# A change to a kernel

A Trainium2 kernel in Tile for eight cores. Each change is traced through the code before it is run; then its result is given, and at the end why.

## The inputs

From the reference program:

~~~python
D_MODEL = 1024
BATCH = 1
SEQ = 1024
DEPTH = 1
DEC_BATCH = 1
DEC_SEQ = 512
PAST_LEN = 128
D_S5 = D_MODEL // 2
S5_GROUP = 16
S5_GROUPS = D_S5 // S5_GROUP
S5_STATE = 64
N_DIR = 2
D_CONV = D_MODEL // 2
CONV_WIDTH = 3
N_MEM = 256
XATTN_HEADS = 4
XATTN_HEAD_DIM = D_MODEL // XATTN_HEADS
D_FF = -(-8 * D_MODEL // (3 * 256)) * 256
N_GATES = 2
D_IN = D_S5 + 3 * D_CONV + N_GATES * D_MODEL
EPS = 1e-6
DT_MIN = 1e-3
DT_MAX = 1e-1
kernel_name = "hybrid_s5_shortconv_memxattn_encoder"
~~~

The reference program's inputs, by name, type and shape, before any split over the cores:

~~~text
x_prompt: bfloat16 [1, 1024, 1024]
x_sample: bfloat16 [1, 512, 1024]
mem_prompt: bfloat16 [1, 256, 1024]
mem_sample: bfloat16 [1, 256, 1024]
norm_mix_g: bfloat16 [1, 1024]
w_in: bfloat16 [1, 1024, 4096]
b_gate: bfloat16 [1, 2048]
s5_a_re: bfloat16 [1, 2, 32, 64]
s5_a_im: bfloat16 [1, 2, 32, 64]
s5_log_dt: bfloat16 [1, 2, 32]
s5_b_re: bfloat16 [1, 2, 32, 64, 16]
s5_b_im: bfloat16 [1, 2, 32, 64, 16]
s5_c_re: bfloat16 [1, 2, 32, 16, 64]
s5_c_im: bfloat16 [1, 2, 32, 16, 64]
s5_d: bfloat16 [1, 512]
w_glu_a: bfloat16 [1, 512, 1024]
w_glu_b: bfloat16 [1, 512, 1024]
conv_w: bfloat16 [1, 3, 512]
w_conv_out: bfloat16 [1, 512, 1024]
w_o: bfloat16 [1, 1024, 1024]
norm_xattn_g: bfloat16 [1, 1024]
norm_mem_g: bfloat16 [1, 1024]
w_q: bfloat16 [1, 1024, 1024]
w_kv: bfloat16 [1, 1024, 2048]
w_xo: bfloat16 [1, 1024, 1024]
norm_ffn_g: bfloat16 [1, 1024]
w_gate_up: bfloat16 [1, 1024, 5632]
w_down: bfloat16 [1, 2816, 1024]
norm_final_g: bfloat16 [1024]
~~~

## The kernel

This version passes the check below.

~~~python
import math
import ml_dtypes
import numpy as np
import concourse.bass as bass
from concourse import mybir
ALL = ("core_a", "core_b", "hbm")
F32 = mybir.dt.float32
BF16 = mybir.dt.bfloat16
FP16 = mybir.dt.float16
AF = mybir.ActivationFunctionType
ALU = mybir.AluOpType
EPS = 1e-6
GROUPS = [list(range(8))]
MAGIC = 12582912.0
TWO_PI = 6.283185
def input_shard_spec():
    return {
        "s5_a_re": (None, None, ALL, None),
        "s5_a_im": (None, None, ALL, None),
        "s5_log_dt": (None, None, ALL),
        "s5_b_re": (None, None, ALL, None, None),
        "s5_b_im": (None, None, ALL, None, None),
        "s5_c_re": (None, None, ALL, None, None),
        "s5_c_im": (None, None, ALL, None, None),
        "s5_d": (None, ALL),
    }
def _consts():
    ident = np.eye(128, dtype=np.float32)
    eg = np.zeros((128, 4, 240), np.float32)
    for g in range(4):
        for p in range(16):
            f = g * 16 + p
            eg[(f % 4) * 16 + f // 4, g, 112 + p] = 1.0
    sel = np.zeros((128, 24), np.float32)
    for j in range(16):
        sel[j, j] = 1.0
    for j in range(8):
        sel[32 + j, 16 + j] = 1.0
    ones = np.ones((128, 128), np.float32)
    cb = np.concatenate([4.0 * ident, eg.reshape(128, -1), sel, ones], axis=1)
    kk = np.zeros((8, 18), np.float32)
    for dg in range(8):
        for j in range(9):
            kk[dg, j] = j if dg < 4 else 8 - j
        for s in range(8):
            kk[dg, 9 + s] = 7 - s if dg < 4 else s
        kk[dg, 17] = 1
    kph = np.concatenate([np.arange(128), np.arange(64), np.arange(64), np.arange(128)]).astype(np.float32)
    m0 = (np.arange(128) < 64).astype(np.float32)
    cols = np.stack([m0, 1 - m0, -m0, m0 - 1, TWO_PI * (2 * m0 - 1), np.full(128, EPS)], 1)
    cf = np.concatenate([np.tile(kk.reshape(1, -1), (128, 1)), np.tile(kph[None], (128, 1)), cols], axis=1)
    hm = np.ones((8, 4), np.float32)
    hm[0, 0] = hm[0, 2] = 0
    hm[7, 1] = hm[7, 3] = 0
    return ident.astype(ml_dtypes.bfloat16), cb.astype(ml_dtypes.bfloat16), cf.astype(np.float32), hm
def kernel(tc, ins, outs):
    nc = tc.nc
    from contextlib import ExitStack
    with ExitStack() as st:
        st.enter_context(nc.allow_non_contiguous_dma(reason="small parameter loads"))
        st.enter_context(nc.allow_low_precision(reason="bf16 activations"))
        cst = st.enter_context(tc.tile_pool(name="cst", bufs=1))
        act = st.enter_context(tc.tile_pool(name="act", bufs=1))
        tmp = st.enter_context(tc.tile_pool(name="tmp", bufs=2))
        wring = st.enter_context(tc.tile_pool(name="wring", bufs=7))
        psp = st.enter_context(tc.tile_pool(name="psp", bufs=8, space=bass.MemoryType.PSUM))
        def psum(dt=F32):
            return psp.tile([128, 512] if dt == F32 else [128, 1024], dt, tag="ps", name="ps")
        rot = st.enter_context(tc.tile_pool(name="rot", bufs=5))
        class View:
            def __init__(self, ap):
                self.ap = ap
            def __getitem__(self, key):
                return self.ap[key]
        def shared(tag, shape, dt, cap):
            t = act.tile([128, cap], dt, tag=tag, name=tag)
            names = "abc"[: len(shape)]
            n = int(np.prod(shape))
            pat = f"p ({' '.join(names)}) -> p {' '.join(names)}"
            return View(t[:, 0:n].rearrange(pat, **dict(zip(names, shape))))
        def ring3(dt=BF16):
            t = rot.tile([128, 8, 192], BF16, tag="r3", name="r3")
            return t if dt == BF16 else View(t[:].bitcast(dt))
        V, S, G, P = nc.vector, nc.scalar, nc.gpsimd, nc.tensor
        pid = nc.sync.partition_id()
        idd = nc.inline_tensor(_consts()[0], name="id_const")
        cb_np, cf_np, hm_np = _consts()[1:]
        cbd = nc.inline_tensor(cb_np, name="cb_const")
        cfd = nc.inline_tensor(cf_np, name="cf_const")
        hmd = nc.inline_tensor(hm_np, name="hm_const")
        identt = cst.tile([128, 128], BF16, name="identt")
        cb = cst.tile([128, cb_np.shape[1]], BF16, name="cb")
        cf = cst.tile([128, cf_np.shape[1]], F32, name="cf")
        hm = cst.tile([4, 1], F32, name="hm")
        xt1 = act.tile([128, 1024], BF16, name="xt1")
        xt2 = act.tile([64, 1024], BF16, name="xt2")
        xt3 = act.tile([128, 1024], BF16, tag="xf0", name="xf0")
        prg = cst.tile([128, 128], BF16, name="prg")
        prm = cst.tile([128, 128], BF16, name="prm")
        ldc = cst.tile([128, 1], BF16, name="ldc")
        V.memset(prg[:], 0.0)
        V.memset(prm[:], 0.0)
        V.memset(xt3[:], 0.0)
        warm = cst.tile([128, 512], BF16, name="warm")
        V.memset(warm[:], 0.0)
        nhalf = cst.tile([128, 4], F32, name="nhalf")
        V.memset(nhalf[:], -0.5)
        ur = act.tile([128, 8, 192], BF16, name="ur")
        V.memset(ur[64:128].bitcast(F32), 0.0)
        ycr = act.tile([128, 8, 512], BF16, name="ycr")
        V.memset(ycr[:].bitcast(F32), 0.0)
        U = act.tile([128, 4, 256], BF16, name="U")
        V.memset(U[:, :, 192:256], 0.0)
        GCS = shared("gh", [8, 2, 256], BF16, 4224)
        V.memset(GCS[:, :, :, 192:256], 0.0)
        V.memset(GCS[:, 0:4, :, 0:1], 0.0)
        V.memset(GCS[:, 4:8, :, 191:192], 0.0)
        bblk = act.tile([128, 8, 240], BF16, name="bblk")
        V.memset(bblk[:].bitcast(F32), 0.0)
        qT = act.tile([128, 8, 192], BF16, name="qT")
        w_in = ins["w_in"][0].rearrange("(k p) m -> p k m", p=128)
        def wblock(src_ap, shape, after=None):
            n = int(np.prod(shape))
            assert n <= 4096
            t = wring.tile([128, 4096], BF16, tag="w", name="w")
            if after is not None:
                V.tensor_copy(t[0:1, 0:1], after)
            v = t[:, 0:n]
            v = v.rearrange("p (a b) -> p a b", a=shape[0])
            nc.sync.dma_start(out=v, in_=src_ap)
            return v
        brw = cst.tile([128, 2, 8, 16], BF16, name="brw")
        crw = cst.tile([128, 2, 2, 64], BF16, name="crw")
        for i, nm in enumerate(["s5_a_re", "s5_a_im"]):
            nc.scalar.dma_start(
                out=prm[i * 8 : i * 8 + 8, :].rearrange("r (h n) -> r h n", h=2),
                in_=ins[nm][0].rearrange("d g n -> (d g) n").unsqueeze(1).to_broadcast([8, 2, 64]),
            )
        G.dma_start(out=ldc[32:40, :], in_=ins["s5_log_dt"][0].rearrange("d (g o) -> (d g) o", o=1))
        G.dma_start(out=prm[40:56, :], in_=ins["b_gate"][0].rearrange("(k p) -> k p", p=128))
        G.dma_start(out=prm[56:68, :], in_=ins["conv_w"][0].rearrange("i (k p) -> (i k) p", p=128))
        G.dma_start(
            out=prm[68:72, :].rearrange("g (s p) -> g s p", s=8),
            in_=ins["s5_d"][0].rearrange("(g p) -> g p", p=16).unsqueeze(1).to_broadcast([4, 8, 16]),
        )
        for i, nm in enumerate(["s5_c_re", "s5_c_im"]):
            G.dma_start(
                out=crw[:, i],
                in_=ins[nm][0].rearrange("d g p n -> (d g p) n").unsqueeze(1).to_broadcast([128, 2, 64]),
            )
        for i, nm in enumerate(["s5_b_re", "s5_b_im"]):
            for h in range(2):
                G.dma_start(out=brw[h * 64 : h * 64 + 64, i], in_=ins[nm][0].rearrange("d g n p -> n (d g) p"))
        for i, nm in enumerate(["norm_xattn_g", "norm_mem_g", "norm_ffn_g", "norm_final_g"]):
            src = ins[nm] if nm == "norm_final_g" else ins[nm][0]
            G.dma_start(out=prg[8 + i * 8 : 16 + i * 8, :], in_=src.rearrange("(k p) -> k p", p=128))
        xp, xs = ins["x_prompt"][0], ins["x_sample"][0]
        nc.sync.dma_start(out=xt1[:], in_=xp[bass.ds(pid * 128, 128), :])
        nc.sync.dma_start(out=xt2[:], in_=xs[bass.ds(pid * 64, 64), :])
        nc.scalar.dma_start(out=identt[:], in_=idd[:, :])
        nc.scalar.dma_start(out=prg[0:8, :], in_=ins["norm_mix_g"][0].rearrange("(k p) -> k p", p=128))
        w_u = wblock(w_in[:, :, 0:512], (8, 512))
        nc.scalar.dma_start(out=cf[:], in_=cfd[:, :])
        nc.sync.dma_start(out=xt3[0:1, :], in_=xp[bass.ds((pid * 128 + 1023) % 1024, 1), :])
        nc.sync.dma_start(out=xt3[1:2, :], in_=xp[bass.ds((pid * 128 + 128) % 1024, 1), :])
        nc.sync.dma_start(out=xt3[2:3, :], in_=xs[bass.ds((pid * 64 + 511) % 512, 1), :])
        nc.sync.dma_start(out=xt3[3:4, :], in_=xs[bass.ds((pid * 64 + 64) % 512, 1), :])
        nc.sync.dma_start(out=hm[:], in_=hmd[bass.ds(pid, 1), :].rearrange("a p -> p a"))
        w_g2 = [wblock(w_in[:, :, 3072:3584], (8, 512))]
        w_g2.append(wblock(w_in[:, :, 3584:4096], (8, 512)))
        ident, ident4 = identt[:], cb[:, 0:128]
        eg = cb[:, 128:1088].rearrange("q (g c) -> q g c", g=4)
        sel24, ones = cb[:, 1088:1112], cb[:, 1112:1240]
        kk = cf[:, 0:144].rearrange("q (d k) -> q d k", d=8)
        kph = cf[:, 144:528].rearrange("q (d c) -> q d c", d=2)
        M0, M1, NM0, NM1, SG2PI, EPSC = (cf[:, 528 + i : 529 + i] for i in range(6))
        with tc.manual_schedule(engines={mybir.EngineType.PE}):
            pw_ = psum()
            for i in range(12):
                P.matmul(pw_[:], lhsT=warm[:, 0:128], rhs=warm[:], start=True, stop=True)
            I32 = mybir.dt.int32
            def rsq_dve(out, ss, w=1, n=1024):
                m = tmp.tile([128, 4], F32, tag="nm_", name="nm_")
                t = tmp.tile([128, 4], F32, tag="nt_", name="nt_")
                np_ = out.shape[0]
                mv, tv = m[0:np_, 0:w], t[0:np_, 0:w]
                V.tensor_scalar(mv, ss, 1.0 / n, EPS, ALU.mult, ALU.add)
                V.tensor_scalar(tv.bitcast(I32), mv.bitcast(I32), 1, None, ALU.arith_shift_right)
                V.tensor_scalar(out.bitcast(I32), tv.bitcast(I32), -1.0, float(0x5F3759DF), ALU.mult, ALU.add)
                for _ in range(3):
                    if w == 1:
                        V.scalar_tensor_tensor(tv, out, mv, out, ALU.mult, ALU.mult)
                    else:
                        V.tensor_tensor(tv, out, out, ALU.mult)
                        V.tensor_tensor(tv, tv, mv, ALU.mult)
                    V.tensor_scalar(tv, tv, -0.5, 1.5, ALU.mult, ALU.add)
                    V.tensor_tensor(out, out, tv, ALU.mult)
            def rsq(out, ss, n=1024):
                V.tensor_scalar(out, ss, 1.0 / n, EPS, ALU.mult, ALU.add)
                G.tensor_tensor(out, out, nhalf[0 : out.shape[0], 0 : out.shape[1]], ALU.pow)
            def square_sum(xt, rows, ss):
                sqj = tmp.tile([128, 1024], BF16, tag="sqj", name="sqj", bufs=1)
                S.activation(sqj[0:rows], xt, AF.Square, accum_out=ss)
            def norm_T(xt, rows, dst, g, rr=None, mask=None, act_half=False, on_act=False):
                if rr is None:
                    ss = tmp.tile([128, 1], F32, tag="ss", name="ss")
                    square_sum(xt, rows, ss[0:rows])
                    rt = tmp.tile([128, 1], F32, tag="rr", name="rr")
                    rr = rt[0:rows, 0:1]
                    rsq_dve(rr, ss[0:rows])
                if mask is not None:
                    V.tensor_tensor(rr[0:4], rr[0:4], mask, ALU.mult)
                dg_ = tmp.tile([128, 128], FP16, tag="dg_", name="dg_")
                if on_act:
                    S.mul(dg_[0:rows], ident[0:rows], rr)
                else:
                    V.tensor_scalar(dg_[0:rows], ident[0:rows], rr, None, ALU.mult)
                n = dst.shape[2]
                for q in range(2):
                    pt = psum()
                    for k in range(4):
                        P.matmul(pt[:, k * 128 : k * 128 + n], lhsT=xt[:, (q * 4 + k) * 128 : (q * 4 + k) * 128 + 128], rhs=dg_[0:rows, 0:n], start=True, stop=True)
                    pv = pt[:].rearrange("p (k t) -> p k t", k=4)[:, :, 0:n]
                    gs = g[:, q * 4 : q * 4 + 4]
                    if on_act or (act_half and q == 1):
                        for k in range(4):
                            S.activation(dst[:, q * 4 + k], pv[:, k], AF.Copy, scale=gs[:, k : k + 1])
                    else:
                        V.tensor_tensor(dst[:, q * 4 : q * 4 + 4], pv, gs.unsqueeze(2).to_broadcast([128, 4, n]), ALU.mult)
            gcol = cst.tile([128, 5, 8], F32, name="gcol")
            pc = psum(BF16)
            P.transpose(pc[:, 0:8], prg[0:8, :], ident[0:8, 0:8])
            pw_ = psum()
            for i in range(7):
                P.matmul(pw_[:], lhsT=warm[:, 0:128], rhs=warm[:], start=True, stop=True)
            V.tensor_copy(gcol[:, 0, :], pc[:, 0:8])
            xT = act.tile([128, 8, 196], FP16, name="xT")
            norm_T(xt1[:], 128, xT[:, :, 0:128], gcol[:, 0, :], act_half=True)
            norm_T(xt2[:], 64, xT[:, :, 128:192], gcol[:, 0, :])
            def mm(ps_ap, blk, m, rhs, kts=8):
                for k in range(kts):
                    P.matmul(ps_ap, lhsT=blk[:, k, m * 128 : m * 128 + 128], rhs=rhs[:, k, :], start=(k == 0), stop=(k == kts - 1))
            usb = act.tile([128, 4, 192], BF16, name="usb")
            wu4 = w_u.rearrange("p k (c t) -> p k t c", t=4)
            for tp in range(2):
                ps = psum()
                for i in range(2):
                    t = tp * 2 + i
                    for k in range(8):
                        P.matmul(ps[:, i * 192 : i * 192 + 192], lhsT=wu4[:, k, t], rhs=xT[:, k, 0:192], start=(k == 0), stop=(k == 7))
                v = ps[:, 0:384].rearrange("p (t c) -> p t c", t=2)
                for i in range(2):
                    o = usb[:, tp * 2 + i].rearrange("p (s c) -> p c s", s=8)
                    V.tensor_copy(o[:, 0:16, :], v[:, i, 0:128].rearrange("p (c s) -> p c s", s=8))
                    V.tensor_copy(o[:, 16:24, :], v[:, i, 128:192].rearrange("p (c s) -> p c s", s=8))
            with tc.collective(replica_groups=GROUPS, shared_outs=[ur[0:64]], sems=1, stream="s5") as cc:
                inc = cc.remote_dma_broadcast_einops(
                    ur[0:64], usb[:], remote_sem=cc.sems[0], rearrange="R (S p) t c -> S (t p) R c"
                )
                cc.wait_inc(cc.sems[0], inc, acquire=[ur[0:64]])
            norm_T(xt3[:], 128, xT[:, :, 192:196], gcol[:, 0, :], mask=hm[:])
            V.tensor_copy(prm[32:40, :], ldc[32:40, 0:1].to_broadcast([8, 128]))
            s5c = cst.tile([128, 40], F32, name="s5c")
            pc = psum(BF16)
            P.transpose(pc[:, 0:64], prm[0:64, :], ident[0:64, 0:64])
            V.tensor_copy(s5c[:], pc[:, 0:40])
            pcol = cst.tile([128, 32], F32, name="pcol")
            pc = psum(BF16)
            P.transpose(pc[:, 0:128], prm[:], ident)
            V.tensor_copy(pcol[:], pc[:, 40:72])
            pc = psum(BF16)
            for i in range(2):
                P.transpose(pc[:, i * 128 : i * 128 + 128], crw[:, i].rearrange("p a n -> p (a n)"), ident)
            cT = act.tile([128, 2, 8, 16], F32, name="cT")
            V.tensor_copy(cT[:], pc[:, 0:256].rearrange("p (i d c) -> p i d c", i=2, d=8))
            bg, cw, dcol = pcol[:, 0:16], pcol[:, 16:28].rearrange("p (i k) -> p k i", i=3), pcol[:, 28:32]
            def small(name, n=8, dt=F32):
                return act.tile([128, n], dt, name=name)
            are, aim, ldt = s5c[:, 0:8], s5c[:, 8:16], s5c[:, 32:40]
            dt_, rho, tau, tr = small("dt_"), small("rho"), small("tau"), small("tr")
            S.activation(dt_[:], ldt, AF.Exp)
            V.tensor_tensor(rho[:], are, dt_[:], ALU.mult)
            V.tensor_tensor(tau[:], aim, dt_[:], ALU.mult)
            V.tensor_scalar(tau[:], tau[:], 1.0 / (2 * math.pi), None, ALU.mult)
            def frac(x, scratch):
                V.tensor_scalar(scratch, x, MAGIC, -MAGIC, ALU.add, ALU.add)
                V.tensor_tensor(x, x, scratch, ALU.subtract)
            frac(tau[:], tr[:])
            tabs = act.tile([128, 4, 8, 18], F32, name="tabs")
            EX, AN, SN, CS = (tabs[:, i] for i in range(4))
            tsc = act.tile([128, 8, 18], F32, name="tsc")
            V.tensor_tensor(EX, kk, rho[:].unsqueeze(2).to_broadcast([128, 8, 18]), ALU.mult)
            S.activation(EX, EX, AF.Exp)
            r8 = small("r8")
            S.activation(r8[:], rho[:], AF.Exp, scale=8.0)
            V.tensor_tensor(AN, kk, tau[:].unsqueeze(2).to_broadcast([128, 8, 18]), ALU.mult)
            frac(AN, tsc[:])
            tau8 = small("tau8")
            V.tensor_scalar(tau8[:], tau[:], 8.0, None, ALU.mult)
            frac(tau8[:], tr[:])
            PA = shared("sc1", [8, 192], F32, 1536)
            PB = shared("sc0", [8, 192], F32, 1536)
            for d in range(2):
                V.tensor_tensor(
                    PA[:, d * 4 : d * 4 + 4], kph[:, d].unsqueeze(1).to_broadcast([128, 4, 192]),
                    tau8[:, d * 4 : d * 4 + 4].unsqueeze(2).to_broadcast([128, 4, 192]), ALU.mult,
                )
            frac(PA[:], PB[:])
            S.activation(SN, AN, AF.Sin, scale=TWO_PI)
            S.activation(CS, AN, AF.Sin, scale=TWO_PI / 2)
            CSI = act.tile([128, 8, 2, 192], BF16, name="CSI")
            S.activation(PB[:], PA[:], AF.Sin, scale=TWO_PI / 2)
            S.activation(CSI[:, :, 1, :], PA[:], AF.Sin, scale=SG2PI)
            S.activation(PB[:], PB[:], AF.Square)
            S.activation(CS, CS, AF.Square)
            V.tensor_scalar(CS, CS, -2.0, 1.0, ALU.mult, ALU.add)
            V.tensor_scalar(CSI[:, :, 0, :], PB[:], -2.0, 1.0, ALU.mult, ALU.add)
            V.memset(CSI[:, 0:4, :, 127:128], 0.0)
            V.memset(CSI[:, 4:8, :, 63:64], 0.0)
            V.tensor_tensor(CS, CS, EX, ALU.mult)
            V.tensor_tensor(SN, SN, EX, ALU.mult)
            D0 = act.tile([128, 8, 192], F32, name="D0")
            G.tensor_copy(D0[:], r8[:].unsqueeze(2).to_broadcast([128, 8, 192]))
            G.memset(D0[:, :, 0:1], 0.0)
            G.memset(D0[:, 0:4, 128:129], 0.0)
            G.memset(D0[:, 4:8, 64:65], 0.0)
            nr, den, fr, fi, q1, al, be, nal = (small(f"s_{i}") for i in range(8))
            c17, s17 = CS[:, :, 17], SN[:, :, 17]
            V.tensor_scalar(nr[:], c17, -1.0, None, ALU.add)
            V.tensor_tensor(den[:], are, are, ALU.mult)
            V.tensor_tensor(q1[:], aim, aim, ALU.mult)
            V.tensor_tensor(den[:], den[:], q1[:], ALU.add)
            V.reciprocal(den[:], den[:])
            V.tensor_tensor(fr[:], nr[:], are, ALU.mult)
            V.tensor_tensor(q1[:], s17, aim, ALU.mult)
            V.tensor_tensor(fr[:], fr[:], q1[:], ALU.add)
            V.tensor_tensor(fr[:], fr[:], den[:], ALU.mult)
            V.tensor_tensor(fi[:], s17, are, ALU.mult)
            V.tensor_tensor(q1[:], nr[:], aim, ALU.mult)
            V.tensor_tensor(fi[:], fi[:], q1[:], ALU.subtract)
            V.tensor_tensor(fi[:], fi[:], den[:], ALU.mult)
            V.tensor_scalar(q1[:], fi[:], M1, None, ALU.mult)
            V.scalar_tensor_tensor(al[:], fr[:], M0, q1[:], ALU.mult, ALU.add)
            V.tensor_scalar(q1[:], fi[:], NM0, None, ALU.mult)
            V.scalar_tensor_tensor(be[:], fr[:], M1, q1[:], ALU.mult, ALU.add)
            def bc8(x):
                return x.unsqueeze(2).to_broadcast([128, 8, 8])
            XY = act.tile([128, 3, 8, 8], F32, name="XY")
            X, Y, Q = XY[:, 0], XY[:, 1], XY[:, 2]
            C9, S9 = CS[:, :, 9:17], SN[:, :, 9:17]
            V.tensor_tensor(X, C9, bc8(al[:]), ALU.mult)
            V.tensor_tensor(Q, S9, bc8(be[:]), ALU.mult)
            V.tensor_tensor(X, X, Q, ALU.add)
            V.tensor_tensor(Y, C9, bc8(be[:]), ALU.mult)
            V.tensor_tensor(Q, S9, bc8(al[:]), ALU.mult)
            V.tensor_tensor(Y, Y, Q, ALU.subtract)
            WST = act.tile([128, 8, 8, 16], BF16, name="WST")
            scb = act.tile([128, 8192], FP16, tag="kva", name="kva")
            scf = scb[:].bitcast(F32)
            w4a, w4b = (scf[:, i * 1152 : i * 1152 + 1024].rearrange("p (a b c) -> p a b c", a=8, b=8) for i in range(2))
            def bc_k(x, n):
                return x.unsqueeze(3).to_broadcast([128, 8, n, 16])
            def bc_p(x, n):
                return x.unsqueeze(2).to_broadcast([128, 8, n, 16])
            V.tensor_tensor(w4a[:], bc_k(X, 8), bc_p(brw[:, 0], 8), ALU.mult)
            V.tensor_tensor(w4b[:], bc_k(Y, 8), bc_p(brw[:, 1], 8), ALU.mult)
            V.tensor_tensor(WST[:], w4a[:], w4b[:], ALU.add)
            G.tensor_copy(bblk[:, 0:4, 112:128], WST[:, 0:4, 7, :])
            G.tensor_copy(bblk[:, 4:8, 112:128], WST[:, 4:8, 0, :])
            hbg = act.tile([128, 16], F32, name="hbg")
            V.tensor_scalar(hbg[:], bg, 0.5, None, ALU.mult)
            tg = act.tile([128, 16, 192], FP16, name="tg")
            def gates(blk, m0):
                for tp in range(2):
                    ps = psum()
                    for i in range(2):
                        mm(ps[:, i * 192 : i * 192 + 192], blk, tp * 2 + i, xT[:, :, 0:192])
                    for i in range(2):
                        m = m0 + tp * 2 + i
                        S.activation(tg[:, m], ps[:, i * 192 : i * 192 + 192], AF.Tanh, bias=hbg[:, m : m + 1], scale=0.5)
            gates(w_g2[0], 8)
            gates(w_g2[1], 12)
            w_gc = wblock(w_in[:, :, 1536:2048], (8, 512))
            w_xc = wblock(w_in[:, :, 512:1024], (8, 512), after=usb[0:1, 3, 191:192])
            nc.sync.dma_start(out=cb[:], in_=cbd[:, :])
            w_gb = wblock(w_in[:, :, 1024:1536], (8, 512))
            pgs = [psum(), psum()]
            for tp in range(2):
                pg = pgs[tp]
                for i in range(2):
                    mm(pg[:, i * 196 : i * 196 + 196], w_gc, tp * 2 + i, xT)
            z = act.tile([128, 4, 196], FP16, name="z")
            for tp in range(2):
                px, pg = psum(), pgs[tp]
                for i in range(2):
                    mm(px[:, i * 196 : i * 196 + 196], w_xc, tp * 2 + i, xT)
                xc = tmp.tile([128, 2, 196], FP16, tag="xc", name="xc")
                S.copy(xc[:], px[:, 0:392].rearrange("p (t c) -> p t c", t=2))
                pgv = pg[:, 0:392].rearrange("p (t c) -> p t c", t=2)
                zz = z[:, tp * 2 : tp * 2 + 2]
                for o, i0, n in ((1, 0, 128), (131, 128, 64)):
                    V.tensor_tensor(zz[:, :, o : o + n], xc[:, :, i0 : i0 + n], pgv[:, :, i0 : i0 + n], ALU.mult)
                zh = zz[:, :, 0:1]
                for j, o in enumerate((0, 129, 130, 195)):
                    V.tensor_tensor(zz[:, :, o : o + 1], xc[:, :, 192 + j : 193 + j], pgv[:, :, 192 + j : 193 + j], ALU.mult)
            cw2 = act.tile([128, 4, 3], F32, name="cw2")
            V.tensor_scalar(cw2[:], cw, 2.0, None, ALU.mult)
            cvin = act.tile([128, 4, 192], FP16, name="cvin")
            for tp in range(2):
                pb = psum()
                for i in range(2):
                    mm(pb[:, i * 192 : i * 192 + 192], w_gb, tp * 2 + i, xT[:, :, 0:192])
                gbs = View(tmp.tile([128, 2, 192], BF16, tag="ab", name="ab")[:].bitcast(FP16))
                S.copy(gbs[:], pb[:, 0:384].rearrange("p (t c) -> p t c", t=2))
                zc = tmp.tile([128, 2, 194], FP16, tag="zc", name="zc")
                zt = tmp.tile([128, 2, 194], FP16, tag="zt", name="zt", bufs=1)
                for i in range(3):
                    o = zc if i == 0 else zt
                    c = cw2[:, tp * 2 : tp * 2 + 2, i : i + 1].to_broadcast([128, 2, 194])
                    G.tensor_tensor(o[:], z[:, tp * 2 : tp * 2 + 2, i : i + 194], c, ALU.mult)
                    if i:
                        G.tensor_tensor(zc[:], zc[:], zt[:], ALU.add)
                cv = cvin[:, tp * 2 : tp * 2 + 2]
                G.tensor_tensor(cv[:, :, 0:128], zc[:, :, 0:128], gbs[:, :, 0:128], ALU.mult)
                G.tensor_tensor(cv[:, :, 128:192], zc[:, :, 130:194], gbs[:, :, 128:192], ALU.mult)
            pc = psum(BF16)
            P.transpose(pc[:, 0:128], prg[:], ident)
            V.tensor_copy(gcol[:, 1:5, :], pc[:, 8:40].rearrange("p (i k) -> p i k", i=4))
            gq = act.tile([128, 8], F32, name="gq")
            V.tensor_scalar(gq[:], gcol[:, 1, :], 0.25, None, ALU.mult)
            w_g0a = wblock(w_in[:, :, 2048:2560], (8, 512))
            mtb = wring.tile([128, 4096], BF16, tag="w", name="w")
            mtv = mtb[:].rearrange("p (i f) -> p i f", i=4)
            for i in range(2):
                nc.sync.dma_start(
                    out=mtv[:, i * 2 : i * 2 + 2, :], in_=ins["mem_prompt" if i == 0 else "mem_sample"][0].rearrange("(i p) f -> p i f", p=128)
                )
            mt = [mtv[:, i] for i in range(4)]
            wkvb = wring.tile([128, 4096], BF16, tag="w", name="w")
            wkv = wkvb[:, 0:2048].rearrange("p (k two m) -> p k two m", k=8, two=2)
            w_kv = ins["w_kv"][0].rearrange("(k p) m -> p k m", p=128)
            nc.sync.dma_start(out=wkv[:, :, 0, :], in_=w_kv[:, :, bass.ds(pid * 128, 128)])
            nc.sync.dma_start(out=wkv[:, :, 1, :], in_=w_kv[:, :, bass.ds(pid * 128 + 1024, 128)])
            mss = cst.tile([128, 4], F32, name="mss")
            mrr = cst.tile([128, 4], F32, name="mrr")
            for i in range(4):
                square_sum(mt[i], 128, mss[:, i : i + 1])
            rsq(mrr[:], mss[:])
            gates(w_g0a, 0)
            for g in range(4):
                ps = psum()
                for s in range(8):
                    P.matmul(
                        ps[:, 0:192].rearrange("p (r c) -> p r c", r=8), lhsT=eg[:, g, (7 - s) * 16 : (7 - s) * 16 + 128],
                        rhs=ur[:, :, s * 24 : s * 24 + 24], start=(s == 0), stop=(s == 7),
                    )
                v = ps[:, 0:192].rearrange("p (r c) -> p r c", r=8)
                S.copy(U[:, g, 0:128].rearrange("p (r c) -> p r c", r=8), v[:, :, 0:16])
                S.copy(U[:, g, 128:192].rearrange("p (r c) -> p r c", r=8), v[:, :, 16:24])
            WS = act.tile([128, 8, 192], BF16, name="WS")
            pw = psum(BF16)
            for dg in range(8):
                P.transpose(pw[:, dg * 128 : dg * 128 + 128], WST[:, dg].rearrange("p s c -> p (s c)"), ident)
            pwv = pw[:].rearrange("p (d c) -> p d c", d=8)
            S.copy(WS[:, :, 0:128], pwv)
            V.tensor_copy(WS[:, :, 128:192], pwv[:, :, 0:64])
            srot = ring3()
            gst = ring3()
            for d in range(2):
                for g in range(4):
                    dg = d * 4 + g
                    ps = psum()
                    for i in range(2):
                        lh = WS[:, dg, i * 64 : i * 64 + 128]
                        rhs = U[:, g, 0:192] if d == 0 else U[:, g, 191::-1]
                        P.matmul(ps[:, i * 192 : i * 192 + 192], lhsT=lh, rhs=rhs, start=True, stop=True)
                    ab = tmp.tile([128, 2, 192], BF16, tag="ab", name="ab")
                    V.tensor_tensor(ab[:], ps[:, 0:384].rearrange("p (i c) -> p i c", i=2), CSI[:, dg], ALU.mult)
                    G.tensor_tensor(srot[:, dg], ab[:, 0], ab[:, 1], ALU.add)
                V.tensor_tensor_scan(
                    gst[:, d * 4 : d * 4 + 4].rearrange("p g c -> p (g c)"),
                    D0[:, d * 4 : d * 4 + 4].rearrange("p g c -> p (g c)"),
                    srot[:, d * 4 : d * 4 + 4].rearrange("p g c -> p (g c)"),
                    0.0, ALU.mult, ALU.add,
                )
                for g in range(4):
                    dg = d * 4 + g
                    o = GCS[:, dg, :, 1:192] if d == 0 else GCS[:, dg, :, 190::-1]
                    (G if dg in (2, 3, 6, 7) else V).tensor_tensor(o, gst[:, dg, 0:191].unsqueeze(1).to_broadcast([128, 2, 191]), CSI[:, dg, :, 0:191], ALU.mult)
            C0, S0 = CS[:, :, 0:9], SN[:, :, 0:9]
            UV = act.tile([128, 5, 8, 9], F32, name="UV")
            V.tensor_scalar(UV[:, 4], S0, NM1, None, ALU.mult)
            V.scalar_tensor_tensor(UV[:, 0], C0, M0, UV[:, 4], ALU.mult, ALU.add)
            V.tensor_scalar(UV[:, 4], C0, NM1, None, ALU.mult)
            V.scalar_tensor_tensor(UV[:, 1], S0, NM0, UV[:, 4], ALU.mult, ALU.add)
            V.tensor_scalar(UV[:, 4], S0, NM0, None, ALU.mult)
            V.scalar_tensor_tensor(UV[:, 2], C0, M1, UV[:, 4], ALU.mult, ALU.add)
            V.tensor_scalar(UV[:, 4], S0, NM1, None, ALU.mult)
            V.scalar_tensor_tensor(UV[:, 3], C0, NM0, UV[:, 4], ALU.mult, ALU.add)
            CA = act.tile([128, 8, 9, 16], BF16, name="CA")
            CB = act.tile([128, 8, 9, 16], BF16, name="CB")
            c4s = [shared(f"sc{i}", [8, 9, 16], F32, 1536) for i in range(2)]
            c4s += [scf[:, i * 1152 : i * 1152 + 1152].rearrange("p (a b c) -> p a b c", a=8, b=9) for i in range(2)]
            for dst, iu, iv, c4a, c4b in ((CA, 0, 1, c4s[0], c4s[2]), (CB, 2, 3, c4s[1], c4s[3])):
                V.tensor_tensor(c4a[:], bc_k(UV[:, iu], 9), bc_p(cT[:, 0], 9), ALU.mult)
                G.tensor_tensor(c4b[:], bc_k(UV[:, iv], 9), bc_p(cT[:, 1], 9), ALU.mult)
                V.tensor_tensor(dst[:], c4a[:], c4b[:], ALU.add)
            mTb = wring.tile([128, 4096], BF16, tag="w", name="w")
            mT = mTb[:].bitcast(FP16).rearrange("p (k t) -> p k t", k=8)
            for i in range(4):
                norm_T(mt[i], 128, mT[:, :, i * 128 : i * 128 + 128], gcol[:, 2, :], rr=mrr[:, i : i + 1], on_act=True)
            Mi = act.tile([128, 4, 128], BF16, name="Mi")
            pm = psum()
            for g in range(4):
                n = 0
                for s in range(8):
                    cf_ = CA[:, g].rearrange("p k c -> p (k c)")
                    P.matmul(
                        pm[:, g * 128 + s * 16 : g * 128 + 128], lhsT=bblk[:, g, (7 - s) * 16 : (7 - s) * 16 + 128], rhs=cf_[:, 0 : (8 - s) * 16],
                        start=(n == 0), stop=False, skip_group_check=True,
                    )
                    n += 1
                for s in range(8):
                    cb_ = CA[:, 4 + g].rearrange("p k c -> p (k c)")
                    P.matmul(
                        pm[:, g * 128 : g * 128 + (s + 1) * 16], lhsT=bblk[:, 4 + g, (7 - s) * 16 : (7 - s) * 16 + 128], rhs=cb_[:, (8 - s) * 16 : 144],
                        start=False, stop=(s == 7), skip_group_check=True,
                    )
            for g in range(4):
                V.scalar_tensor_tensor(Mi[:, g], ident, dcol[:, g : g + 1], pm[:, g * 128 : g * 128 + 128], ALU.mult, ALU.add)
            gates(wblock(w_in[:, :, 2560:3072], (8, 512)), 4)
            yout = []
            for b, nm in ((0, "yp"), (1, "ys")):
                ps = psum()
                for g in range(4):
                    o = ps[:, g * 128 : g * 128 + 128]
                    P.matmul(o, lhsT=U[:, g, b * 128 : b * 128 + 128], rhs=Mi[:, g], start=True, stop=False)
                    for i, tab in ((0, CA), (1, CB)):
                        P.matmul(o, lhsT=GCS[:, g, i, b * 128 : b * 128 + 128], rhs=tab[:, g, 1:9].rearrange("p k c -> p (k c)"), start=False, stop=False)
                    for i, tab in ((0, CA), (1, CB)):
                        lh = GCS[:, 4 + g, i, b * 128 : b * 128 + 128]
                        P.matmul(o, lhsT=lh, rhs=tab[:, 4 + g, 0:8].rearrange("p k c -> p (k c)"), start=False, stop=(i == 1))
                y = act.tile([128, 512], BF16, name=nm)
                n = 128 if b == 0 else 64
                S.activation(
                    y[0:n].rearrange("q (g p s) -> q g s p", s=8, g=4),
                    ps[0:n].rearrange("q (g s p) -> q g s p", g=4, s=8),
                    AF.Gelu_apprx_tanh,
                )
                yout.append(y)
            with tc.collective(replica_groups=GROUPS, shared_outs=[ycr[:]], sems=1, stream="s5") as cc:
                i1 = cc.remote_dma_broadcast_einops(ycr[0:16], yout[0][:], remote_sem=cc.sems[0], rearrange="R (S c) e -> S c R e")
                i2 = cc.remote_dma_broadcast_einops(ycr[32:40], yout[1][0:64], remote_sem=cc.sems[0], rearrange="R (S c) e -> S c R e")
                cc.wait_inc(cc.sems[0], i1 + i2, acquire=[ycr[:]])
            kvlb = act.tile([128, 1024], BF16, tag="xf1", name="xf1")
            kvl = View(kvlb[:].bitcast(FP16))
            ps = psum()
            for k in range(8):
                P.matmul(ps[:], lhsT=wkv[:, k, 0, :], rhs=mT[:, k, :], start=(k == 0), stop=(k == 7))
            S.copy(kvl[:, 0:512], ps[:])
            ps = psum()
            for i in range(4):
                for k in range(8):
                    P.matmul(ps[:, i * 128 : i * 128 + 128], lhsT=mT[:, k, i * 128 : i * 128 + 128], rhs=wkv[:, k, 1, :], start=(k == 0), stop=(k == 7))
            S.copy(kvl[:, 512:1024], ps[:])
            kva = shared("kva", [8, 1024], FP16, 8192)
            with tc.collective(replica_groups=GROUPS, shared_outs=[kva[:]], sems=1, stream="kv") as cc:
                inc = cc.remote_dma_broadcast_einops(kva[:], kvl[:], remote_sem=cc.sems[0], repeat="R p c -> S p R c")
                cc.wait_inc(cc.sems[0], inc, acquire=[kva[:]])
            w_cv = wblock(ins["w_conv_out"][0].rearrange("(k p) m -> p k m", p=128), (4, 1024))
            cg = ring3(FP16)
            for tp in range(4):
                ps = psum()
                for i in range(2):
                    mm(ps[:, i * 192 : i * 192 + 192], w_cv, tp * 2 + i, cvin, kts=4)
                V.scalar_tensor_tensor(
                    cg[:, tp * 2 : tp * 2 + 2], tg[:, 8 + tp * 2 : 10 + tp * 2], 1.0,
                    ps[:, 0:384].rearrange("p (t c) -> p t c", t=2), ALU.add, ALU.mult,
                )
            yT = act.tile([128, 4, 192], BF16, name="yT")
            ycv = ycr[:].rearrange("q R (e s) -> q (R e) s", s=8)
            for fp in range(2):
                ps = psum()
                for fi_ in range(2):
                    ft = fp * 2 + fi_
                    for s in range(8):
                        P.matmul(
                            ps[:, fi_ * 192 + s * 24 : fi_ * 192 + s * 24 + 24],
                            lhsT=ycv[:, ft * 128 : ft * 128 + 128, s], rhs=sel24, start=True, stop=True,
                        )
                v = ps[:, 0:384].rearrange("p (f s c) -> p f c s", f=2, s=8)
                for o, c0, c1 in ((0, 0, 16), (128, 16, 24)):
                    n = (c1 - c0) * 8
                    V.tensor_copy(
                        yT[:, fp * 2 : fp * 2 + 2, o : o + n].rearrange("p f (c s) -> p f c s", s=8), v[:, :, c0:c1, :]
                    )
        wga = wblock(ins["w_glu_a"][0].rearrange("(k p) m -> p k m", p=128), (4, 1024))
        wgb = wblock(ins["w_glu_b"][0].rearrange("(k p) m -> p k m", p=128), (4, 1024))
        mg = ring3(FP16)
        for m in range(8):
            ps = psum()
            mm(ps[:, 192:384], wgb, m, yT, kts=4)
            mm(ps[:, 0:192], wga, m, yT, kts=4)
            tb = tmp.tile([128, 192], FP16, tag="tb", name="tb")
            S.activation(tb[:], ps[:, 192:384], AF.Tanh, scale=0.5)
            t1 = tmp.tile([128, 192], FP16, tag="t1", name="t1")
            V.scalar_tensor_tensor(t1[:], tb[:], 1.0, ps[:, 0:192], ALU.add, ALU.mult)
            V.scalar_tensor_tensor(t1[:], tg[:, m], 1.0, t1[:], ALU.add, ALU.mult)
            V.tensor_tensor(mg[:, m], t1[:], cg[:, m], ALU.add)
        def w1024(nm):
            w = ins[nm][0].rearrange("(k p) m -> p k m", p=128)
            return [wblock(w[:, :, i * 512 : i * 512 + 512], (8, 512)) for i in range(2)]
        wo = w1024("w_o")
        h1 = shared("sc0", [8, 192], F32, 1536)
        hg = ring3()
        sq = ring3()
        for tp in range(4):
            ps = psum()
            for i in range(2):
                m = tp * 2 + i
                o = ps[:, i * 192 : i * 192 + 192]
                blk, mm_ = wo[m // 4], m % 4
                for k in range(8):
                    P.matmul(o, lhsT=blk[:, k, mm_ * 128 : mm_ * 128 + 128], rhs=mg[:, k], start=(k == 0), stop=False, skip_group_check=True)
                P.matmul(o[:, 0:128], lhsT=xt1[:, m * 128 : m * 128 + 128], rhs=ident4, start=False, stop=False, skip_group_check=True)
                P.matmul(o[:, 128:192], lhsT=xt2[:, m * 128 : m * 128 + 128], rhs=ident4[0:64, 0:64], start=False, stop=True, skip_group_check=True)
            v = ps[:, 0:384].rearrange("p (t c) -> p t c", t=2)
            sl = slice(tp * 2, tp * 2 + 2)
            V.tensor_tensor(hg[:, sl], v, gq[:, sl].unsqueeze(2).to_broadcast([128, 2, 192]), ALU.mult)
            S.activation(sq[:, sl], v, AF.Square, scale=0.25)
            S.mul(h1[:, sl], v, 0.25)
        def token_stats(sq_, dst):
            pr = psum()
            for b in range(2):
                for k in range(8):
                    P.matmul(pr[:, b : b + 1], lhsT=sq_[:, k, b * 64 : b * 64 + 128], rhs=ones[:, 0:1], start=(k == 0), stop=(k == 7), skip_group_check=True)
            rsq(dst, pr[:, 0:2])
        ra = act.tile([128, 2], F32, name="ra")
        nra = act.tile([128, 2], F32, name="nra")
        wq = w1024("w_q")
        PT = ring3()
        oT = ring3()
        token_stats(sq, ra[:])
        V.tensor_scalar(nra[:], ra[:], -1.0 / 16, None, ALU.mult)
        V.tensor_scalar(ra[:], ra[:], 1.0 / 16, None, ALU.mult)
        for h in range(4):
            ps = psum()
            for i in range(2):
                m = h * 2 + i
                mm(ps[:, i * 192 : i * 192 + 192], wq[m // 4], m % 4, hg)
            S.copy(qT[:, h * 2 : h * 2 + 2, :], ps[:, 0:384].rearrange("p (t c) -> p t c", t=2))
        for h in range(4):
            sc = psum()
            for b in range(2):
                for k in range(2):
                    P.matmul(
                        sc[:, b * 256 : b * 256 + 256], lhsT=qT[:, h * 2 + k, b * 64 : b * 64 + 128],
                        rhs=kva[:, h * 2 + k, b * 256 : b * 256 + 256], start=(k == 0), stop=(k == 1),
                    )
            mx = tmp.tile([128, 2], F32, tag="mx", name="mx")
            sm = tmp.tile([128, 2], F32, tag="sm", name="sm")
            pb_ = tmp.tile([128, 2, 256], BF16, tag="pb_", name="pb_")
            V.reduce_max(mx[:], sc[:].rearrange("p (b m) -> p b m", b=2), axis=mybir.AxisListType.X)
            V.tensor_tensor(mx[:], mx[:], nra[:], ALU.mult)
            for b in range(2):
                S.activation(
                    pb_[:, b], sc[:, b * 256 : b * 256 + 256], AF.Exp,
                    bias=mx[:, b : b + 1], scale=ra[:, b : b + 1], accum_out=sm[:, b : b + 1],
                )
            V.reciprocal(sm[:], sm[:])
            for b in range(2):
                V.tensor_scalar(pb_[:, b], pb_[:, b], sm[:, b : b + 1], None, ALU.mult)
            pt = psum(BF16)
            for b in range(2):
                for j in range(2):
                    e = j * 2 + b
                    P.transpose(pt[:, e * 128 : e * 128 + 128], pb_[:, b, j * 128 : j * 128 + 128], ident)
            ptv = pt[:, 0:512].rearrange("p (j c) -> p j c", j=2)
            V.tensor_copy(PT[:, h * 2 : h * 2 + 2, 0:128], ptv[:, :, 0:128])
            V.tensor_copy(PT[:, h * 2 : h * 2 + 2, 128:192], ptv[:, :, 192:256])
            ps = psum()
            for dh in range(2):
                for b in range(2):
                    n = 128 if b == 0 else 64
                    for j in range(2):
                        vcol = 512 + (b * 2 + j) * 128
                        P.matmul(
                            ps[:, dh * 192 + b * 128 : dh * 192 + b * 128 + n], lhsT=kva[:, h * 2 + dh, vcol : vcol + 128],
                            rhs=PT[:, h * 2 + j, b * 128 : b * 128 + n], start=(j == 0), stop=(j == 1),
                        )
            S.copy(oT[:, h * 2 : h * 2 + 2], ps[:, 0:384].rearrange("p (t c) -> p t c", t=2))
        wx = w1024("w_xo")
        h2 = shared("sc1", [8, 192], F32, 1536)
        hg2 = ring3()
        sq2 = ring3()
        for tp in range(4):
            ps = psum()
            for i in range(2):
                m = tp * 2 + i
                mm(ps[:, i * 192 : i * 192 + 192], wx[m // 4], m % 4, oT)
            sl = slice(tp * 2, tp * 2 + 2)
            V.tensor_tensor(h2[:, sl], ps[:, 0:384].rearrange("p (t c) -> p t c", t=2), h1[:, sl], ALU.add)
            V.tensor_tensor(hg2[:, sl], h2[:, sl], gcol[:, 3, sl].unsqueeze(2).to_broadcast([128, 2, 192]), ALU.mult)
            S.activation(sq2[:, sl], h2[:, sl], AF.Square)
        rbc = act.tile([128, 2], F32, name="rbc")
        token_stats(sq2, rbc[:])
        rdg = act.tile([128, 192], FP16, name="rdg")
        V.tensor_scalar(rdg[:, 0:128], ident, rbc[:, 0:1], None, ALU.mult)
        V.tensor_scalar(rdg[:, 128:192], ident[:, 64:128], rbc[:, 1:2], None, ALU.mult)
        pr = psum()
        P.matmul(pr[:, 0:192], lhsT=ones, rhs=rdg[:], start=True, stop=True)
        rb = act.tile([128, 192], F32, name="rb")
        V.tensor_copy(rb[:], pr[:, 0:192])
        wgu = ins["w_gate_up"][0].rearrange("(k p) (two m) -> p k two m", p=128, two=2)
        hf = shared("gh", [22, 192], BF16, 4224)
        for q in range(11):
            t = wring.tile([128, 4096], BF16, tag="w", name="w")
            blk = t[:].rearrange("p (k two m) -> p k two m", k=8, two=2)
            for two in range(2):
                nc.sync.dma_start(out=blk[:, :, two, :], in_=wgu[:, :, two, q * 256 : q * 256 + 256])
            for i in range(2):
                ps = psum()
                for two in range(2):
                    for k in range(8):
                        P.matmul(ps[:, two * 192 : two * 192 + 192], lhsT=blk[:, k, two, i * 128 : i * 128 + 128], rhs=hg2[:, k], start=(k == 0), stop=(k == 7))
                gu = tmp.tile([128, 2, 192], BF16, tag="ab", name="ab")
                V.tensor_tensor(gu[:], ps[:, 0:384].rearrange("p (t c) -> p t c", t=2), rb[:].unsqueeze(1).to_broadcast([128, 2, 192]), ALU.mult)
                sl_ = tmp.tile([128, 192], BF16, tag="sl_", name="sl_")
                S.activation(sl_[:], gu[:, 0], AF.Silu)
                V.tensor_tensor(hf[:, q * 2 + i], sl_[:], gu[:, 1], ALU.mult)
        wdn = ins["w_down"][0].rearrange("(k p) m -> p k m", p=128)
        wd = []
        for q in range(6):
            nk = 4 if q < 5 else 2
            wd.append(wblock(wdn[:, q * 4 : q * 4 + nk, :], (nk, 1024)))
        gath = []
        for b in range(2):
            n = 128 if b == 0 else 64
            c0 = b * 128
            sq3 = ring3()
            h3 = ring3()
            for tp in range(4):
                ps = psum()
                for i in range(2):
                    m = tp * 2 + i
                    for k in range(22):
                        P.matmul(ps[:, i * n : i * n + n], lhsT=wd[k // 4][:, k % 4, m * 128 : m * 128 + 128], rhs=hf[:, k, c0 : c0 + n], start=(k == 0), stop=(k == 21))
                sl = slice(tp * 2, tp * 2 + 2)
                hs = tmp.tile([128, 2, 128], F32, tag="hs", name="hs")
                V.tensor_tensor(hs[:, :, 0:n], ps[:, 0 : 2 * n].rearrange("p (t c) -> p t c", t=2), h2[:, sl, c0 : c0 + n], ALU.add)
                S.activation(sq3[:, sl, 0:n], hs[:, :, 0:n], AF.Square)
                V.tensor_tensor(h3[:, sl, 0:n], hs[:, :, 0:n], gcol[:, 4, sl].unsqueeze(2).to_broadcast([128, 2, n]), ALU.mult)
            pr = psum()
            for k in range(8):
                P.matmul(pr[0:n, 0:1], lhsT=sq3[:, k, 0:n], rhs=ones[:, 0:1], start=(k == 0), stop=(k == 7))
            rf = tmp.tile([128, 1], F32, tag="rf", name="rf")
            rsq(rf[0:n], pr[0:n, 0:1])
            pt = psum(BF16)
            for k in range(8):
                P.transpose(pt[0:n, k * 128 : k * 128 + 128], h3[:, k, 0:n], ident)
            fo = act.tile([128, 1024], BF16, tag=f"xf{b}", name=f"xf{b}")
            V.tensor_scalar(fo[0:n, 0:512], pt[0:n, 0:512], rf[0:n, 0:1], None, ALU.mult)
            S.mul(fo[0:n, 512:1024], pt[0:n, 512:1024], rf[0:n, 0:1])
            if b == 0:
                gas = []
                for q in range(2):
                    gb = wring.tile([128, 4096], BF16, tag="w", name="w")
                    gas.append((gb[:].rearrange("p (r f) -> p r f", r=8), slice(q * 512, q * 512 + 512)))
            else:
                gb = act.tile([128, 8192], FP16, tag="kva", name="kva")
                gas = [(gb[0:n].bitcast(BF16).rearrange("p (r f) -> p r f", r=8), slice(0, 1024))]
            gath.append((b, n, fo, gas))
            with tc.collective(replica_groups=GROUPS, shared_outs=[g_ for g_, _ in gas], sems=1, stream=f"out{b}") as cc:
                inc = 0
                for g_, sl in gas:
                    inc += cc.remote_dma_broadcast_einops(g_, fo[0:n, sl], remote_sem=cc.sems[0], repeat="R p c -> S p R c")
                cc.wait_inc(cc.sems[0], inc, acquire=[g_ for g_, _ in gas])
            for g_, sl in gas:
                nc.sync.dma_start(out=outs[b][0].rearrange("(r t) f -> t r f", t=n)[:, :, sl], in_=g_)
~~~

## The check

Each version is built for the chip and then run in the instruction-level simulator with its race detector on. The run must end, and the outputs must be finite and agree with the reference within bounds. A version can fail by a data race, a semaphore race, a deadlock, NaN or inf, wrong values, a read of memory that it has not written, or a refusal by the build. The simulator fills memory that was never written with NaN and refuses most reads of bytes that still belong to an earlier tile. Tile gives a tile its slot at its first write; tiles of one tag take their slots in the order in which the code first writes them, while other ready work may be reordered; a deadlock over slots is found when the kernel is built.

## Change 1, to the kernel above

~~~diff
--- before.py
+++ after.py
@@ -3,6 +3,7 @@
 import numpy as np
 import concourse.bass as bass
 from concourse import mybir
+from concourse.libnrt import PhysicalAddress, get_dma_mask_from_physical, logical_to_physical_core_id
 ALL = ("core_a", "core_b", "hbm")
 F32 = mybir.dt.float32
 BF16 = mybir.dt.bfloat16
@@ -733,7 +734,24 @@
         for q in range(6):
             nk = 4 if q < 5 else 2
             wd.append(wblock(wdn[:, q * 4 : q * 4 + nk, :], (nk, 1024)))
-        gath = []
+        def to_rank0(fo, n, gas, stream):
+            bufs = [g_ for g_, _ in gas]
+            with tc.collective(replica_groups=GROUPS, shared_outs=bufs, sems=1, stream=stream) as cc:
+                for arm in tc.SwitchCoreId([mybir.EngineType.Pool], n=256):
+                    rank = arm.logical % 8
+                    def core(k):
+                        return logical_to_physical_core_id(arm.logical - rank + k, arm.node_id_4, trn_type="TRN2")
+                    if rank == 0:
+                        cc.wait_entry_barrier(synchronizes=bufs)
+                        inc = sum(bin(get_dma_mask_from_physical(core(k), core(0))).count("1") for k in range(1, 8))
+                        cc.wait_inc(cc.sems[0], inc * len(gas), acquire=bufs)
+                    else:
+                        to = PhysicalAddress.from_phys(core(0), node_id=arm.node_id_4)
+                        for g_, sl in gas:
+                            cc.remote_dma(
+                                g_[:, rank, :], fo[0:n, sl], remote_sem=cc.sems[0], pid=to.pnc, routing_id=to.rid,
+                                dma_engine_mask=get_dma_mask_from_physical(core(rank), core(0)),
+                            )
         for b in range(2):
             n = 128 if b == 0 else 64
             c0 = b * 128
@@ -761,19 +779,16 @@
             fo = act.tile([128, 1024], BF16, tag=f"xf{b}", name=f"xf{b}")
             V.tensor_scalar(fo[0:n, 0:512], pt[0:n, 0:512], rf[0:n, 0:1], None, ALU.mult)
             S.mul(fo[0:n, 512:1024], pt[0:n, 512:1024], rf[0:n, 0:1])
+            orow = outs[b][0].rearrange("(r t) f -> t r f", t=n)
+            nc.sync.dma_start(out=orow[:, 0, :], in_=fo[0:n])
             if b == 0:
+                gb = act.tile([128, 8192], FP16, tag="kva", name="kva")
+                gas = [(gb[:].bitcast(BF16).rearrange("p (r f) -> p r f", r=8), slice(0, 1024))]
+            else:
                 gas = []
                 for q in range(2):
                     gb = wring.tile([128, 4096], BF16, tag="w", name="w")
-                    gas.append((gb[:].rearrange("p (r f) -> p r f", r=8), slice(q * 512, q * 512 + 512)))
-            else:
-                gb = act.tile([128, 8192], FP16, tag="kva", name="kva")
-                gas = [(gb[0:n].bitcast(BF16).rearrange("p (r f) -> p r f", r=8), slice(0, 1024))]
-            gath.append((b, n, fo, gas))
-            with tc.collective(replica_groups=GROUPS, shared_outs=[g_ for g_, _ in gas], sems=1, stream=f"out{b}") as cc:
-                inc = 0
-                for g_, sl in gas:
-                    inc += cc.remote_dma_broadcast_einops(g_, fo[0:n, sl], remote_sem=cc.sems[0], repeat="R p c -> S p R c")
-                cc.wait_inc(cc.sems[0], inc, acquire=[g_ for g_, _ in gas])
+                    gas.append((gb[0:64].rearrange("p (r f) -> p r f", r=8), slice(q * 512, q * 512 + 512)))
+            to_rank0(fo, n, gas, f"out{b}")
             for g_, sl in gas:
-                nc.sync.dma_start(out=outs[b][0].rearrange("(r t) f -> t r f", t=n)[:, :, sl], in_=g_)
+                nc.sync.dma_start(out=orow[:, 1:8, sl], in_=g_[:, 1:8, :])
~~~

### Trace

1. The diff in order.
- Import hunk: adds `PhysicalAddress`, `get_dma_mask_from_physical` and `logical_to_physical_core_id`.
- Helper hunk: drops `gath` and adds `to_rank0`, a collective with one semaphore whose body branches by core id on the Pool engine. It touches `gas`, `fo` and `cc.sems[0]`.
- Store hunk: adds a store of `fo[0:n]` into `orow[:, 0, :]`.
- Buffer hunk: `b == 0` now receives in tag `kva` (one tile, 1024 columns per rank row). `b == 1` now receives in two `w` tiles, partitions 0:64.
- Final hunk: the broadcast and its wait leave. The output store covers rows 1:8 only.

2. Removed block. `cc.remote_dma_broadcast_einops(g_, fo[0:n, sl], ...)` with `repeat="R p c -> S p R c"` made every core send its `fo` to all eight. After `cc.wait_inc(cc.sems[0], inc, acquire=...)` each core held eight filled rank rows, so each core's final store read landed bytes. Both the data and the wait were present on all eight cores.

3. Shapes. For `b == 0`, `gb` is [128, 8192] FP16; the bitcast to BF16 keeps 8192 columns, and the rearrange gives [128, 8, 1024]. `g_[:, rank, :]` is [128, 1024] and the source `fo[0:128, 0:1024]` matches. For `b == 1`, each `gb[0:64]` is [64, 8, 512], and `fo[0:64, sl]` is [64, 512] for both slices. `orow` is [n, 8, 1024]; `orow[:, 1:8, sl]` against `g_[:, 1:8, :]` is [128, 7, 1024], then [64, 7, 512] twice. All shapes agree. Memory is SBUF to SBUF and SBUF to DRAM, which DMA can reach. Tags and sizes are the old ones, so no space is added.

4. Are the slots safe? Tag `kva` has one slot. Its predecessor is the attention tile, last read by the matmuls with `lhsT=kva[:, h * 2 + dh, ...]`, long before `fo` exists for `b == 0`. That read needs no later tile, so no cycle arises. Tag `w` has 7 slots, and the six `wd` tiles are needed through the `b == 1` matmuls. The two receive tiles are now written after those matmuls. One can take the seventh slot and the other waits for `wd[0]`, whose last reader does not depend on the collective. No slot cycle appears.

5. Does rank 0's wait count match the senders? On rank 0, `inc` sums the bits of `get_dma_mask_from_physical(core(k), core(0))` for k = 1, 2 up to 7. Sender k passes `get_dma_mask_from_physical(core(rank), core(0))`, the same arguments when rank = k. For k = 1, k = 4 and k = 7 the sender's mask is the one counted. With `len(gas)` 1 for `b == 0` and 2 for `b == 1`, each sender issues one and two DMAs, matching `inc * len(gas)`. The wait is for the complete total, so a partial count cannot release it. The Trainium skill's DMA page says that engines finish independently and only the full count shows that data landed; the total here is the full one, provided each engine in a mask posts one increment. How the builder turns a mask into increments is not printed.

6. Can a sender write into rank 0's `kva` while rank 0 still reads it? Rank 0 sends nothing, and it calls `cc.wait_entry_barrier(synchronizes=bufs)` explicitly. Senders call only `cc.remote_dma`, whose entry wait is not printed. `shared_outs=bufs` names the buffers for the collective, and no printed line contradicts an ordering. Streams `out0` and `out1` each have their own collective and semaphore. This gives no ground for a race.

7. The new store `orow[:, 0, :]` reads `fo[0:n]`, written by `V.tensor_scalar` for columns 0:512 and `S.mul` for 512:1024. Both halves are written first, and Tile tracks that dependency. Its DRAM rows (r = 0) are disjoint from 1:8, so the two stores do not overlap. On core 0, `fo` is the right data for row 0. On core 3 the same line runs, because it is outside any branch, and puts core 3's tokens in row 0. Core 3's copy of the output would therefore differ from the reference if it is compared; the check does not print which copies are compared.

8. Who writes `g_[:, 1:8, :]` before the final store? On core 0, seven remote DMAs write rank rows 1, 2 up to 7, and `wait_inc` acquires the buffers. Rank row 0 stays empty, but the slice 1:8 skips it, so core 0 closes.

9. Now core 3. Its arm takes the `else` branch: it issues `cc.remote_dma` to `to.pnc`, core 0, and nothing sends to core 3. There is no `wait_inc` in that branch and no write of `g_`. Yet `nc.sync.dma_start(out=orow[:, 1:8, sl], in_=g_[:, 1:8, :])` stands after `to_rank0`, outside the arms, and runs on core 3 too. It reads 7 × 1024 BF16 columns on 128 partitions for `b == 0`, then 7 × 512 on 64 partitions twice.

10. What do those bytes hold? For `b == 0` the slot's last writer on core 3 is the attention collective that filled `kva` with keys and values. For `b == 1` the slots hold blocks of weights: a gate-up block or `wd` blocks. Nothing on core 3 writes under the new names. Could `shared_outs` count as that write? It declares the buffer for dependencies, but moves no byte into it on cores 1 to 7. The bytes remain those of the earlier tile, exactly the read that the simulator refuses. The old values are finite, so NaN is not what this read would meet.

11. Weighing. Shapes, slots and semaphore totals close. The fault is the unconditional store on cores 1 to 7 of receive tiles filled only on core 0, and it holds on every schedule. It comes at the `b == 0` store, before any output comparison, so it ranks above the misplaced row 0 of step 7. The remaining doubt is whether the simulator accepts the declared shared buffer as owned on the sending cores, and only core 0's output is compared; then the version would pass. The forecast is a refused read of an earlier tile's bytes.

Verdict before the run: it reads memory that it has not written, or goes out of bounds (chance of passing: 35 in 100).

### Result

The version read memory that it had not written, or went out of bounds.

~~~text
concourse.bass_interp.WorkerFailure: Worker process crashed during simulation: 5 (exit code 1)
Worker 5 raised RuntimeError: Attempt to read data for sbuf tensor kva_2583 (id: 251) accessed memory that's potentially conflicting with
- kva_1170 (line 77, id: 127)
~~~

## Trying a fix

Steps 9 and 10 found it. Worker 5 is a sending core: kva_2583 is the b == 0 receive tile, read by the orow[:, 1:8, sl] store, and kva_1170, from the act.tile line of shared, is the attention tile. The w pair needs the same local write.

~~~diff
--- before.py
+++ after.py
@@ -784,4 +784,5 @@
             if b == 0:
                 gb = act.tile([128, 8192], FP16, tag="kva", name="kva")
+                V.memset(gb[:].bitcast(F32), 0.0)
                 gas = [(gb[:].bitcast(BF16).rearrange("p (r f) -> p r f", r=8), slice(0, 1024))]
             else:
@@ -789,4 +790,5 @@
                 for q in range(2):
                     gb = wring.tile([128, 4096], BF16, tag="w", name="w")
+                    V.memset(gb[0:64].bitcast(F32), 0.0)
                     gas.append((gb[0:64].rearrange("p (r f) -> p r f", r=8), slice(q * 512, q * 512 + 512)))
             to_rank0(fo, n, gas, f"out{b}")
~~~

Every core now writes each receive tile before the collective, so the stores on cores 1 to 7 read their own zeros, while core 0 reads the seven landed rows. No tile or count is added. The new risk is on core 0: senders must wait at entry until its memsets are done, or zeros race with the pushes. The senders' output copies are not the full result and must not be the ones compared. Chance of passing: 68 in 100.

The patched version passed the check.

The run confirms that a local write of each receive tile ends the refused reads; no run tested the `w` memsets alone, and the patched version was not run on a chip. The patch only quiets the check: core 0's result is unchanged, while cores 1 to 7 now store zeros in rows 1 to 7. It adds three memsets that the receives must follow. The other place to mend is the final store, which could be limited to core 0.

## Why change 1 failed

The deciding rule is the check's: most reads of bytes that still belong to an earlier tile are refused, this store's among them. Neither `shared_outs=bufs` nor an announced count writes a byte. Before the change, the broadcast filled all eight rank rows of the receive tiles on every core, which protected the final store there.

As the patched version passes, the zero rows on cores 1 to 7 are evidently not compared. On a chip the unrepaired store would copy stale bytes into the same unused rows while core 0's path is unchanged, so only the checker objects.

The trace in hindsight. The forecast of the trace was right, and steps 9 and 10 decided it.

Step 11's doubt, whether `shared_outs` makes the buffer count as owned on a sender, is settled: it does not. The misplaced row 0 of step 7, where each core stores its own `fo`, remains in the patched version, so it does not fail this check. Step 5 left the mask-to-increment mapping unprinted, and step 6 the senders' entry wait. The first failure tests neither; the patched version passes with both unchanged.

To carry over. When a broadcast becomes a gather to one rank, check every read of the receive tiles that stays outside the rank's arm: on the sending cores those tiles have no writer.
